# A change to a kernel

A Trainium2 kernel in raw Bass. Each change is traced through the code before it is run; then its result is given, and at the end why.

## The inputs

From the reference program:

~~~python
D_MODEL = 1024
BATCH = 1
SEQ = 2048
DEPTH = 1
DEC_BATCH = 8
DEC_SEQ = 1
PAST_LEN = 16384
PAGE_SIZE = 128
POOL_WIDTH = D_MODEL // 2
POOL_WINDOWS = (2, 4, 8, 16)
N_POOL_GROUPS = len(POOL_WINDOWS)
POOL_GROUP = POOL_WIDTH // N_POOL_GROUPS
POOL_BUF = max(POOL_WINDOWS) - 1
CONV_WIDTH = D_MODEL - POOL_WIDTH
CONV_K = 31
CONV_BUF = CONV_K - 1
D_MIX = POOL_WIDTH + CONV_WIDTH
D_IN = POOL_WIDTH + 2 * CONV_WIDTH
N_EXPERTS = 64
N_EXPERT_GROUPS = 8
TOPK_GROUPS = 4
TOP_K = 8
D_EXPERT = D_MODEL // 4
ROUTED_SCALE = 2.5
EXPERT_BLOCK = 128
EPS = 1e-6
kernel_name = "hybrid_pool_conformer_moe_adaln_step"
_drawn_inputs = setup_inputs
def setup_inputs(seed: int = 0) -> dict:
    key = jax.random.key(seed)
    ks = jax.random.split(key, 32)
    f32 = jnp.float32
    n = lambda k, shape, s: jax.random.normal(k, shape, f32) * s
    D = D_MODEL
    return {
        "x_prompt": n(ks[0], (BATCH, SEQ, D), 1.0),
        "x_sample": n(ks[1], (DEC_BATCH, DEC_SEQ, D), 1.0),
        "state_pool": n(ks[2], (DEPTH, DEC_BATCH, POOL_BUF, POOL_WIDTH), 1.0),
        "state_conv": n(ks[3], (DEPTH, DEC_BATCH, CONV_BUF, CONV_WIDTH), 1.0),
        "c_prompt": n(ks[4], (BATCH, D), 1.0),
        "c_sample": n(ks[5], (DEC_BATCH, D), 1.0),
        "w_ada": n(ks[6], (DEPTH, D, 6 * D), 0.5 * D ** -0.5),
        "b_ada": n(ks[7], (DEPTH, 6 * D), 0.01),
        "g_mix": 1.0 + n(ks[8], (DEPTH, D), 0.1),
        "w_in": n(ks[9], (DEPTH, D, D_IN), D ** -0.5),
        "w_pool": n(ks[10], (DEPTH, N_POOL_GROUPS, POOL_GROUP, POOL_GROUP), POOL_GROUP ** -0.5),
        "pool_scale": 1.0 + n(ks[11], (DEPTH, POOL_WIDTH), 0.1),
        "w_dw": n(ks[12], (DEPTH, CONV_K, CONV_WIDTH), CONV_K ** -0.5),
        "b_dw": n(ks[13], (DEPTH, CONV_WIDTH), 0.01),
        "ln_g": 1.0 + n(ks[14], (DEPTH, CONV_WIDTH), 0.1),
        "ln_b": n(ks[15], (DEPTH, CONV_WIDTH), 0.01),
        "w_out": n(ks[16], (DEPTH, D_MIX, D), D_MIX ** -0.5),
        "g_ffn": 1.0 + n(ks[17], (DEPTH, D), 0.1),
        "w_router": n(ks[18], (DEPTH, D, N_EXPERTS), D ** -0.5),
        "b_router": n(ks[19], (DEPTH, N_EXPERTS), 0.01),
        "w_gate": n(ks[20], (DEPTH, N_EXPERTS, D, D_EXPERT), D ** -0.5),
        "w_up": n(ks[21], (DEPTH, N_EXPERTS, D, D_EXPERT), D ** -0.5),
        "w_down": n(ks[22], (DEPTH, N_EXPERTS, D_EXPERT, D), D_EXPERT ** -0.5),
        "ws_gate": n(ks[23], (DEPTH, D, D_EXPERT), D ** -0.5),
        "ws_up": n(ks[24], (DEPTH, D, D_EXPERT), D ** -0.5),
        "ws_down": n(ks[25], (DEPTH, D_EXPERT, D), D_EXPERT ** -0.5),
        "w_ada_final": n(ks[26], (D, 2 * D), 0.5 * D ** -0.5),
        "b_ada_final": n(ks[27], (2 * D,), 0.01),
        "g_final": 1.0 + n(ks[28], (D,), 0.1),
    }
def setup_inputs(seed=0):
    import zlib
    import numpy as np
    out = dict(_drawn_inputs(seed))
    spreads = {}
    factors = {'b_dw': 7.062, 'ln_b': 23.045, 'b_ada_final': 4.337}
    for name, (base, spread) in spreads.items():
        noise = np.random.default_rng([zlib.crc32(name.encode()), seed]).standard_normal(out[name].shape)
        drawn = base * np.exp(spread * noise) if base else spread * noise
        out[name] = __import__('jax').numpy.asarray(drawn.astype(out[name].dtype))
    for name, factor in factors.items():
        out[name] = (out[name] * factor).astype(out[name].dtype)
    return out
~~~

## The kernel

This version passes the check below. Parts that the changes do not touch are left out, as marked.

~~~python
from contextlib import ExitStack, contextmanager
import concourse.bass as bass
from concourse import mybir
F32 = mybir.dt.float32
F32R = mybir.dt.float32r
BF16 = mybir.dt.bfloat16
I32 = mybir.dt.int32
U32 = mybir.dt.uint32
ACT = mybir.ActivationFunctionType
ALU = mybir.AluOpType
AX = mybir.AxisListType
ds = bass.ds
P = 128
D = 1024
KD = D // P
# ... lines 16 to 19 left out
NC = NS + 1
PW = 512
CH = PW // P
DIN = 3 * PW
ZC = DIN // P
POOLB, CONVB, TAPS = 15, 30, 31
NE, NG, TOPG, TOPK = 64, 8, 4, 8
# ... lines 27 to 31 left out
SUP = 256
TPS = SUP // P
NSUP = SEQ // SUP
NTILE = SEQ // P
# ... lines 36 to 41 left out
MAXB = (T * TOPK) // P + NE
NBT = MAXB + 7
NORD = NE + 1
BEGINS, GOES_ON, FLAGS = 1, 2, 4
UG, UD = KD, KE * D // 512
UW = UG + UD
FB = 4
# ... lines 49 to 55 stand in the diff
        self.base, self.n = 0, 0
    @property
    def now(self):
        return self.base + self.n
    def step(self, k=1):
        self.n += k
        return self.now
# ... lines 63 to 73 left out
class Goal:
    def __init__(self, eng, name, start, step):
        self.eng, self.by, self.reg = eng, step, eng.alloc_register(name)
        eng.reg_mov(self.reg, start)
    def wait(self, sem):
        self.eng.wait_ge(sem, self.reg)
        self.eng.reg_add(self.reg, self.reg, self.by)
def wait(eng, sem, value):
    if isinstance(value, int) and value <= 0:
        return
    eng.wait_ge(sem, value)
def program(nc, a, const, out):
    ctx = ExitStack()
    def sem(name):
        return ctx.enter_context(nc.semaphore(name))
    def sb(name, shape, dt=F32, stack=ctx):
        return stack.enter_context(nc.sbuf_tensor("b_" + name, shape, dt))
    def dram(name, shape, dt=F32):
        return nc.dram_tensor(name, shape, dt, kind="Internal").ap()
    def bank(name):
        return ctx.enter_context(nc.psum_tensor(name, [P, 512], F32))
    mod_d = dram("mod_d", (NC, 8 * D))
# ... lines 96 to 105 left out
    zbp, zb = pair("zb")
    lyp, (ly, ms) = pair("ly")
    mxp, mx = pair("mx")
    ident = sb("ident", [P, P]); ones = sb("ones", [P, P]); half = sb("half", [P, 1])
    btab = sb("btab", [1, 2, NBT], I32)
    ctab = sb("ctab", [1, NORD], I32)
    win = sb("win", [P, KD, DIN])
    stage = win[:].rearrange("p k n -> p (k n)").rearrange("p (u n) -> p u n", n=512)
    names = """const_in c_in small_in win_in wout_in state_in bc_in zero_st init_st edge_st xres_in x1_st h2_st smod_in
        dve_link pool_link w_ready w_st csig prep_pe prep_act c_ready mod_filled mod_drained mod1_t aff_ready bc_ready
        xt_filled h_filled tp_drained zp_filled zw_filled zl_filled z_drained ly_filled ly_drained
        mix_filled mix_drained lg_filled lg_drained rk_filled rk_drained xsq xms xrs xn_ready lnv lnr
        x1_ready x1_sq x1_ms x1_rs h2_ready a_ready a_taken d_ready conv_link m_ready pairs_ready
        pool_const dve_const sm_x sm_h sm_state sm_y edge_tp edge_ready
        cnt_filled cnt_ready row_in table_in tables_ready w_landed w_hi w_lo scatb gu_filled sg_ready hh_ready
        gx_filled gx_hi gx_lo ht_filled ht_hi ht_lo o_filled o_act o_dve frow_in fsam_in f_sum f_x f_sq f_ms f_rs f_aff f_y""".split()
    S = {n: sem(n) for n in names}
    for n in ("ada_in", "adab_in", "xin_in", "scat"):
        S[n] = [sem(f"{n}0"), sem(f"{n}1")]
    S["gath"] = [sem(f"gath{i}") for i in range(NX)]
    for n in ("fa_in", "fl_in", "hx_in", "fin_st"):
        S[n] = [sem(f"{n}{i}") for i in range(FB)]
    S["modrow_st"] = [sem(f"modrow_st{i}") for i in range(4)]
    front = ExitStack()
    def f(name, shape, dt=F32):
        return sb(name, shape, dt, front)
    tri = f("tri", [P, P])
    poolfix = f("poolfix", [P, CH, 16]); iota64 = f("iota64", [P, NE]); base17 = f("base17", [P, NE])
    thr = f("thr", [NE, EB]); uinc = f("uinc", [NE, NE])
    vecs = f("vecs", [24, P]); vecT = f("vecT", [P, 24]); dwr = f("dwr", [P, PW]); wdw = f("wdw", [P, CH, TAPS])
    router_b = f("router_b", [P, NE]); w_router = f("w_router", [P, KD, NE]); w_pool = f("w_pool", [P, CH, P])
    A1T = f("A1T", [P, KD, NC]); B1T = f("B1T", [P, KD, NC])
    g1b = f("g1b", [P, D]); A2b = f("A2b", [P, D]); B2b = f("B2b", [P, D])
    big = f("big", [P, 2, KD, 512])
    hT = f("hT", [P, KD, SUP])
    av = f("av", [P, CH, SUP]); a_buf = f("a_buf", [P, CH, CONVB + SUP]); u_buf = f("u_buf", [P, CH, POOLB + SUP])
    y = f("y", [P, CH, SUP]); dd = f("dd", [P, CH, SUP]); mixP = f("mixP", [P, CH, SUP]); mixC = f("mixC", [P, TPS, CH, P])
    sgt = f("sgt", [P, 2, SUP]); vv = f("vv", [P, 2, SUP]); pa = f("pa", [P, 2, POOLB + SUP])
    xin = [f("xin0", [P, D]), f("xin1", [P, D])]; xres = f("xres", [P, D]); x1b = f("x1b", [P, D]); h2 = f("h2", [P, D])
    h2T = f("h2T", [P, KD, P]); yn = f("yn", [P, PW]); junk = f("junk", [P, D], BF16)
    st = f("st", [P, 16]); bn6 = f("bn6", [P, 6]); bn2 = f("bn2", [P, 2])
    sg_r = f("sg_r", [P, TPS, NE]); sel = f("sel", [P, TPS, NE]); m8 = f("m8", [P, TPS * NG, 8])
    gsc = f("gsc", [P, TPS, NG + TOPG]); gm = f("gm", [P, TPS, 8]); grep = f("grep", [P, TPS, NG + TOPG])
    pen = f("pen", [P, TPS, NG]); rep = f("rep", [P, TPS, NE]); Mt = f("Mt", [P, TPS, NE]); Macc = f("Macc", [P, NE])
    prod = f("prod", [P, NS * TAPS]); wts = f("wts", [P, TPS, 1 + NE]); wsum = f("wsum", [P, 2, TPS])
    ri = f("ri", [P, 3, TPS, NE], I32); dst = f("dst", [P, TPS, NE]); dk = f("dk", [P, TPS, TOPK])
    rows = f("rows", [P, TPS, TOPK], I32); tokid = f("tokid", [P, TPS], I32)
# ... lines 153 to 161 stand in the diff
    late = ExitStack()
    full_c = sb("full_c", [P, CH, NS, TAPS], F32, late); full_p = sb("full_p", [P, CH, NS, POOLB + 1], F32, late)
    strow = [dwr, sb("strow1", [P, PW], F32, late), sb("strow2", [P, PW], F32, late)]
    xs = sb("xs", [NS, D], F32, late)
# ... lines 166 to 174 stand in the diff
    lt = g("lt", [P, NCOL], I32)
    xg = [g(f"xg{i}", [P, HW]) for i in range(NX)]
    xh = g("xh", [P, KD, P], F32R); xl = g("xl", [P, KD, P], F32R)
    sgx = [g("sgx0", [P, DE]), g("sgx1", [P, DE])]; hh = g("hh", [P, DE]); hth = g("hth", [P, KE, P], F32R); htl = g("htl", [P, KE, P], F32R)
    ob = [g(f"ob{i}", [P, D]) for i in range(NX)]
    gidx = [g(f"gidx{i}", [P, 1], I32) for i in range(NX)]; sidx = [g(f"sidx{i}", [P, 1], I32) for i in range(NX)]
    heavy = ExitStack()
    wh = sb("wh", [P, 2 * UW, 512], F32R, heavy)
    wl = sb("wl", [P, 2 * UW, 512], F32R, heavy)
    heavy.close()
    fin = ExitStack()
    sb("shared_wh", [P, UW, 512], F32, fin)
    fa = [sb(f"fa{i}", [P, D], F32, fin) for i in range(FB)]; fy = [sb(f"fy{i}", [P, D], F32, fin) for i in range(2)]
    sb("shared_wl", [P, UW, 512], F32, fin)
    fy += [sb(f"fy{i}", [P, D], F32, fin) for i in range(2, FB)]
    g2s, Bfs, Afs = (sb(n, [NS, D], F32, fin) for n in ("g2s", "Bfs", "Afs"))
    fjunk = sb("fjunk", [P, D], BF16, fin); fst = sb("fst", [P, 3, NTILE + 1], F32, fin)
# ... lines 192 to 200 left out
    ada_cols = [(w_ada, a["b_ada"], n * 512) for n in range(12)] + [(w_fin, b_fin, n * 512) for n in range(4)]
    mod_row = lambda m, r0, r1: mod_d[r0:r1, m * D:(m + 1) * D]
# ... lines 203 to 210 left out
    def _(sp):
# ... lines 212 to 215 left out
        sp.dma_start(c9[NS:NC, :], a["c_prompt"]).then_inc(S["c_in"], 16)
        for i, name in enumerate(("b_dw", "ln_g", "ln_b", "pool_scale")):
# ... lines 218 to 220 left out
        sp.dma_start(router_b[:], a["b_router"].to_broadcast([P, NE])).then_inc(S["small_in"], 16)
        sp.dma_start(w_router[:], a["w_router"][0].rearrange("(k p) n -> p k n", p=P)).then_inc(S["small_in"], 16)
        sp.dma_start(w_pool[:], a["w_pool"][0].rearrange("g c d -> c g d")).then_inc(S["small_in"], 16)
        def load_x(s, j):
            sp.dma_start(xin[j][:], x_p[ds(s * SUP + j * P, P), :]).then_inc(S["xin_in"][j], 16)
# ... lines 226 to 228 left out
                load_x(s, j)
        shared = [a["ws_gate"][0], a["ws_up"][0], a["ws_down"][0]]
        stage_gu = stage.rearrange("p (s u) (g n) -> p s u g n", s=2, g=2)
        stage_d = stage.rearrange("p (s u) n -> p s (u n)", s=2)[:, :, UG * 512:]
        def load_w(set_, gate, up, down):
            sp.dma_start(stage_gu[:, set_, 0:UG, 0, :], gate.rearrange("(k p) n -> p k n", p=P)).then_inc(S["w_landed"], 16)
            sp.dma_start(stage_gu[:, set_, 0:UG, 1, :], up.rearrange("(k p) n -> p k n", p=P)).then_inc(S["w_landed"], 16)
# ... lines 236 to 242 stand in the diff
            sp.dma_start(big[:, n % 2, :, :], w[:, :, c0:c0 + 512]).then_inc(S["ada_in"][n % 2], 16)
            if n >= 2:
                sp.wait_ge(S["mod_drained"], n - 1)
            sp.dma_start(mbias[:, n % 2, :], b[0:1, c0:c0 + 512].to_broadcast([NC, 512])).then_inc(S["adab_in"][n % 2], 16)
            if n >= 2:
                sp.dma_start(mod_d[:, (n - 2) * 512:(n - 1) * 512], mrow[:, (n - 2) % 4, :]).then_inc(S["modrow_st"][(n - 2) % 4], 16)
            if n == 1:
                load_x(0, 0)
                load_x(0, 1)
            if 4 <= n < 4 + KD:
                sp.dma_start(win[:, n - 4, :], a["w_in"][0, (n - 4) * P:(n - 3) * P, :]).then_inc(S["win_in"], 16)
            if n == 8:
                reload_x(1)
            if n == 5:
                sp.wait_ge(S["pool_const"], 4)
                sp.dma_start(hf_d[T:T + P, 0:D], x1b[:]).then_inc(S["zero_st"], 16)
                sp.dma_start(hf_d[T:T + P, D:HW], x1b[:, 0:HW - D]).then_inc(S["zero_st"], 16)
                lists = list_d.rearrange("(p c) w -> p (c w)", p=P)
# ... lines 261 to 274 stand in the diff
        sp.dma_start(h2[:], a["g_ffn"].to_broadcast([P, D])).then_inc(S["bc_in"], 16)
        sp.dma_start(acc_d.rearrange("(t p) n -> p t n", p=P),
                     x1b[:, :].unsqueeze(1).to_broadcast([P, TROWS // P, D])).then_inc(S["zero_st"], 16)
        sp.wait_ge(S["init_st"], 32)
        sp.wait_ge(S["mod1_t"], 1)
        sp.dma_start(xs[:], x_s).then_inc(S["state_in"], 16)
        sp.dma_start(strow[0][0:NS * POOLB, :], a["state_pool"][0].rearrange("b t c -> (b t) c")).then_inc(S["state_in"], 16)
# ... lines 282 to 316 left out
        sp.wait_ge(S["w_landed"], 48)
        load_w(1, *expert(1))
        step(NSUP, False, True)
        sp.wait_ge(S["xt_filled"], 2 * NTILE)
        sp.dma_start(biota, const["biota"]).then_inc(S["row_in"], 16)
        sp.dma_start(xin[1][0:NS, :], a["g_ffn"].to_broadcast([NS, D])).then_inc(S["xin_in"][1], 16)
        sp.wait_ge(S["h2_ready"], NTILE)
# ... lines 324 to 329 stand in the diff
        sp.dma_start(out[3][0, 0], edge[0:CONVB, 1, :]).then_inc(S["edge_st"], 16)
        sp.dma_start(out[4][0, :, POOLB - 1, :], edge[0:NS, 2, :]).then_inc(S["edge_st"], 16)
# ... lines 332 to 342 stand in the diff
            load_w(set_, *weights)
        sp.wait_ge(S["tables_ready"], 1)
        next_w(2, 0, expert(2))
        with sp.Fori(0, (NORD - 5) // 2) as q:
            next_w(2 * q + 3, 1, expert(2 * q + 3))
            next_w(2 * q + 4, 0, expert(2 * q + 4))
        next_w(NE - 1, 1, expert(NE - 1))
# ... lines 350 to 352 left out
        def load_hf(i):
            sp.dma_start(hx[i % FB], hf_d[ds(i * P, P), 0:D]).then_inc(S["hx_in"][i % FB], 16)
        def load_acc(i):
            nt = rows_of(i)
            sp.dma_start(fa[i % FB][0:nt, :], acc_d[ds(i * P, nt), :]).then_inc(S["fa_in"][i % FB], 16)
        def load_x1(i):
# ... lines 359 to 364 stand in the diff
        load_hf(2)
        load_hf(3)
        sp.wait_ge(S["w_lo"], UW * NORD)
        load_hf(4)
        load_hf(5)
        for i in range(FB):
# ... lines 371 to 391 left out
    def _(pool):
# ... lines 393 to 412 left out
        def diff(s, g_, first, post):
# ... lines 414 to 417 left out
            for lev in range(g_ + 1):
                sh_ = 1 << lev
                o = pa[:, lev % 2, 0:n - sh_]
                chain(G.tensor_tensor(o, cur[:, sh_:n], cur[:, 0:n - sh_], ALU.add))
                cur, n = pa[:, lev % 2, :], n - sh_
            mean = pa[:, (g_ + 1) % 2, 0:SUP]
# ... lines 424 to 428 left out
            chain(G.tensor_tensor(dd[:, g_, :], mean, u_buf[:, g_, POOLB:POOLB + SUP], ALU.subtract))
            G.tensor_copy(u_buf[:, g_, 0:POOLB], u_buf[:, g_, SUP:SUP + POOLB]).then_inc(S["d_ready"], 1)
        def amul(s, j, post):
# ... lines 432 to 435 left out
            G.tensor_tensor(av[:, j, :], sgt[:, j % 2, :], vv[:, j % 2, :], ALU.mult).then_inc(S["a_ready"], 1)
# ... lines 437 to 487 left out
        scatter(NSUP - 2)
        x1_power(lt_i.now, NS)
        scatter(NSUP - 1)
        scatter(NSUP, 1, NS)
        pool.wait_ge(S["scat"][0], 16 * TOPK * (NSUP + 1))
        pool.wait_ge(S["scat"][1], 16 * TOPK * NSUP)
        def gather(b, j):
            G.indirect_dma_start(xg[j][:], None, hf_d, bass.IndirectOffsetOnAxis(ap=gidx[j][:, 0:1], axis=0)).then_inc(S["gath"][j], 16)
        front_stored(pool)
        pool.wait_ge(S["tables_ready"], 1)
        pool.wait_ge(S["table_in"], 16)
        def ids(b, dst_):
            col = pool.value_load(btab[0:1, 0, ds(b, 1)], min_val=0, max_val=PADCOL)
            G.tensor_copy(dst_[:], lt[:, ds(col, 1)]).then_inc(S["pool_link"], 1)
            linked.wait(S["pool_link"])
        for b in range(NX):
            ids(b, gidx[b])
            gather(b, b)
# ... lines 506 to 510 left out
        def turn(q, half):
            for h in range(2):
# ... lines 513 to 522 left out
                G.indirect_dma_start(acc_d, bass.IndirectOffsetOnAxis(ap=sidx[i][:, 0:1], axis=0),
                                     ob[i][:], None, compute_op=ALU.add).then_inc(S["scatb"], 16)
# ... lines 525 to 533 left out
        for i in range(NTILE + 1):
# ... lines 535 to 538 left out
            G.tensor_tensor(fy[i % FB][0:nt, :], fa[i % FB][0:nt, :], B, ALU.add).then_inc(S["f_y"], 1)
    @block.scalar
    def _(act):
# ... lines 542 to 546 left out
        A.copy(cT[:].rearrange("p k c -> p (k c)"), ly[:, 0:KD * NC]).then_inc(S["prep_act"], 1)
# ... lines 548 to 556 left out
        def x_square(j, count):
            act.wait_ge(S["xin_in"][j], 16 * count)
            square(xin[j], st[:, j:j + 1], S["xsq"])
        def xt_drain(j):
            n = xt.now
            for h in range(2):
                act.wait_ge(S["xt_filled"], 2 * n + h + 1)
                for kk in range(4):
                    k = 4 * h + kk
                    last = A.activation(hT[:, k, j * P:(j + 1) * P], tp[h][:, kk * P:(kk + 1) * P], ACT.Identity,
                                        scale=A1T[:, k, NS:NC], bias=B1T[:, k, NS:NC])
                last.then_inc(S["tp_drained"], 1)
            xt.step(); tpu.step()
        def pool_drain(nt=SUP):
            for g_ in range(CH):
                act.wait_ge(S["zp_filled"], zp.step())
                A.activation(mixP[:, g_, 0:nt], zb[z.n % 2][:, 0:nt], ACT.Copy, scale=vecT[:, 12 + g_:13 + g_]).then_inc(S["z_drained"], 1)
                z.step()
        def win_drain(s, first, part):
            for g_ in range(CH if part == 0 else 0):
# ... lines 577 to 579 left out
                A.copy(u_buf[:, g_, POOLB:POOLB + SUP], zb[z.n % 2][:, 0:SUP]).then_inc(S["z_drained"], 1)
                z.step()
            for j in ((0,) if part == 0 else (1, 2, 3)):
# ... lines 583 to 585 left out
                A.activation(sgt[:, j % 2, :], zb[z.n % 2][:, 0:SUP], ACT.Sigmoid).then_inc(S["z_drained"], 1)
                z.step()
                act.wait_ge(S["zw_filled"], wn.step())
                A.copy(vv[:, j % 2, :], zb[z.n % 2][:, 0:SUP]).then_inc(S["z_drained"], 1)
                z.step()
        def ln_drain(j, nt=P):
            act.wait_ge(S["zl_filled"], ti.now + j + 1)
            for c in range(CH):
                last = A.activation(mixC[:, j, c, 0:nt], zb[z.n % 2][:, c * P:c * P + nt], ACT.Silu,
# ... lines 595 to 658 left out
        zv = zb[z.n % 2][:, 0:ZC * NS].rearrange("p (c t) -> p c t", c=ZC)
# ... lines 660 to 663 left out
        for i in range(3):
            act.wait_ge(S["edge_tp"], i + 1)
            src = zb[z.n % 2][:].rearrange("p (c r) -> p c r", c=CH)
# ... lines 667 to 681 left out
        for i, n in enumerate((POOLB, CONVB, NS, NS)):
            act.wait_ge(S["edge_tp"], 4 + i)
            A.copy(edge[0:n, i, :], zb[z.n % 2][0:n, :]).then_inc(S["edge_ready"], 1)
# ... lines 685 to 689 left out
        def silu(b, j):
            act.wait_ge(S["gu_filled"], b + 1)
            A.activation(sgx[j][:], zb[j][:, 0:DE], ACT.Silu).then_inc(S["sg_ready"], 1)
# ... lines 693 to 698 left out
            A.copy(hth[:].rearrange("p k t -> p (k t)"), ly[:, 0:DE]).then_inc(S["ht_hi"], 1)
        def word_of(b):
            return act.value_load(btab[0:1, 1, ds(b, 1)], min_val=0, max_val=WORDS - 1)
        def next_buffer(word):
            return ((word >> 2 & 1)) * -1 + 1
        def round_w(sn, units):
            for u in units:
# ... lines 706 to 711 stand in the diff
        round_w(0, range(UG, UW))
        silu(0, 0)
        gx(1)
        act.wait_ge(S["w_landed"], 96)
        round_w(1, range(UG))
        ht(0)
        round_w(1, range(UG, UW))
        def turn(q, half):
            for h in range(2):
# ... lines 721 to 730 left out
                A.copy(ob[i][:, 0:512], mx[0][:]).then_inc(S["o_act"], 1)
# ... lines 732 to 758 left out
    def _(dve):
        V = nc.vector
# ... lines 761 to 771 left out
        dve.wait_ge(S["c_in"], 32)
        V.tensor_tensor(c9[:], c9[:], cs9[:], ALU.mult).then_inc(S["c_ready"], 1)
        def mod_drain(n):
            dve.wait_ge(S["mod_filled"], n + 1)
            dve.wait_ge(S["adab_in"][n % 2], 16 * (n // 2 + 1))
            if n >= 4:
                dve.wait_ge(S["modrow_st"][n % 4], 16 * (n // 4))
# ... lines 779 to 784 stand in the diff
        dve.wait_ge(S["prep_act"], 2)
        V.tensor_copy(B1T[:].rearrange("p k c -> p (k c)"), tp[0][:, 0:KD * NC]).then_inc(S["aff_ready"], 1)
        for k in range(KD):
            last = V.tensor_scalar(A1T[:, k, :], tp[0][:, (KD + k) * NC:(KD + k + 1) * NC], 1.0, vecT[:, 16 + k:17 + k], ALU.add, ALU.mult)
        last.then_inc(S["aff_ready"], 1)
        def xn_ms(j, nt=P):
            dve.wait_ge(S["xsq"], xt.now + 1)
            V.tensor_scalar(st[0:nt, 2 + j:3 + j], st[0:nt, j:j + 1], 1.0 / D, EPS, ALU.mult, ALU.add).then_inc(S["xms"], 1)
            xt.step()
        def xn(j, n, nt=P):
            dve.wait_ge(S["xrs"], n)
            V.tensor_scalar(xin[j][0:nt, :], xin[j][0:nt, :], st[0:nt, 4 + j:5 + j], None, ALU.mult).then_inc(S["xn_ready"], 1)
        def take(p, first):
# ... lines 798 to 800 left out
            V.tensor_copy(a_buf[:, :, CONVB:CONVB + SUP], av[:]).then_inc(S["a_taken"], 1)
        def conv(p, first, prev):
            dve.wait_ge(S["a_taken"], p + 1)
            if not first:
                dve.wait_ge(S["ly_filled"], ti.now)
                dve.wait_ge(S["mix_drained"], 2 * ti.now)
            for n in range(2):
                for k in range(TAPS):
# ... lines 809 to 812 left out
                    for c in (2 * n, 2 * n + 1):
                        win_, sum_ = a_buf[:, c, k:k + SUP], mx[n][:, (c % 2) * SUP:(c % 2 + 1) * SUP]
                        if k == 0:
                            ins = V.tensor_scalar(sum_, win_, wdw[:, c, 0:1], vecT[:, c:c + 1], ALU.mult, ALU.add)
                        else:
                            dve.wait_ge(S["conv_link"], cv.now - 1)
                            o = y[:, c, :] if k == TAPS - 1 else sum_
                            ins = V.scalar_tensor_tensor(o, win_, wdw[:, c, k:k + 1], sum_, ALU.mult, ALU.add)
                        ins.then_inc(S["conv_link"], 1)
                        cv.step()
        def norm(i, nt=P):
# ... lines 824 to 826 left out
            V.tensor_scalar(st[0:nt, 6:7], bn2[0:nt, 1:2], EPS, None, ALU.add).then_inc(S["lnv"], 1)
            dve.wait_ge(S["lnr"], i + 1)
            V.tensor_scalar(yn[0:nt, :], ly[0:nt, :], bn2[0:nt, 0:1], st[0:nt, 7:8], ALU.subtract, ALU.mult).then_inc(S["ly_drained"], 1)
        def residual(i, first, nt=P):
            if not first:
                dve.wait_ge(S["x1_st"], 16 * i)
            for n in range(2):
                dve.wait_ge(S["mix_filled"], 2 * i + n + 1)
                V.tensor_tensor(x1b[0:nt, n * 512:(n + 1) * 512], mx[n][0:nt, :], g1b[0:nt, n * 512:(n + 1) * 512],
                                ALU.mult).then_inc(S["mix_drained"], 1)
            dve.wait_ge(S["mix_drained"], 2 * i + 2)
            dve.wait_ge(S["xres_in"], 16 * i + 16)
            V.tensor_tensor(x1b[0:nt, :], x1b[0:nt, :], xres[0:nt, :], ALU.add).then_inc(S["x1_ready"], 1)
        def mixer_ms(i, nt=P):
            dve.wait_ge(S["x1_sq"], i + 1)
            V.tensor_scalar(st[0:nt, 9:10], st[0:nt, 8:9], 1.0 / D, EPS, ALU.mult, ALU.add).then_inc(S["x1_ms"], 1)
        def mixer_in(i, first, nt=P):
# ... lines 844 to 848 left out
            V.tensor_tensor(h2[0:nt, :], h2[0:nt, :], B2b[0:nt, :], ALU.add).then_inc(S["h2_ready"], 1)
        def route(lg, group, tiles=TPS, nt=P):
# ... lines 851 to 853 left out
            chain(V.tensor_tensor(sel[n, w], sg_r[n, w], router_b[n].unsqueeze(1).to_broadcast([nt, tiles, NE]), ALU.add))
# ... lines 855 to 858 left out
            chain(V.tensor_tensor(gsc[n, w, 0:NG], m8_[:, :, :, 0], m8_[:, :, :, 1], ALU.add))
# ... lines 860 to 867 left out
            chain(V.tensor_tensor(sel8, sel8, pen_.unsqueeze(2).to_broadcast([nt, tiles * NG, 8]), ALU.add))
# ... lines 869 to 877 left out
            chain(V.tensor_reduce(wsum[n, 0, w], rep[n, w], AX.X, ALU.add))
# ... lines 879 to 883 left out
        def slots(group, tiles=TPS, nt=P):
# ... lines 885 to 887 left out
            for t in range(tiles):
                chain(V.tensor_tensor(Macc[n, :], Macc[n, :], Mt[n, t], ALU.add))
# ... lines 890 to 892 left out
            chain(V.scalar_tensor_tensor(dst[n, w], ri[n, 1, w], float(NCOL), ri[n, 2, w], ALU.mult, ALU.add))
            chain(V.tensor_tensor(dst[n, w], dst[n, w], base17[n, :].unsqueeze(1).to_broadcast([nt, tiles, NE]), ALU.add))
# ... lines 895 to 899 left out
            chain(V.tensor_scalar(tokid[:], tokid[:], float(SUP), None, ALU.add))
# ... lines 901 to 932 left out
            mixer_ms(i)
            mixer_in(i, False)
        def bcast(gain, nt=P, sem_=None):
            dve.wait_ge(S["bc_in"], 64)
            chain(V.scalar_tensor_tensor(A2b[0:nt, :], A2b[0:nt, :], 1.0, gain[0:nt, :], ALU.add, ALU.mult))
        for j in range(TPS):
# ... lines 939 to 945 stand in the diff
        dve.wait_ge(S["prep_act"], 3)
        dve.wait_ge(S["pool_const"], 7)
        for r in range(2):
            for j in range(TPS):
                xn_ms(j)
            for j in range(TPS):
# ... lines 952 to 965 left out
        V.tensor_tensor(hT[:, :, 0:NS], xsT[:], B1T[:, :, 0:NS], ALU.add).then_inc(S["sm_h"], 1)
# ... lines 967 to 974 left out
        for c in range(CH):
            w = 2 << c
            pc = prod[:].rearrange("p (b t) -> p b t", b=NS)
            chain(V.tensor_tensor(pc, full_c[:, c], wdw[:, c, :].unsqueeze(1).to_broadcast([P, NS, TAPS]), ALU.mult))
            chain(V.tensor_reduce(ysm[:, c, :], pc, AX.X, ALU.add))
            chain(V.tensor_scalar(ysm[:, c, :], ysm[:, c, :], vecT[:, c:c + 1], None, ALU.add))
            chain(V.tensor_reduce(dsm[:, c, :], full_p[:, c, :, 16 - w:16], AX.X, ALU.add))
# ... lines 982 to 987 left out
        chain(V.scalar_tensor_tensor(A2b[0:NS, :], A2b[0:NS, :], 1.0, xin[1][0:NS, :], ALU.add, ALU.mult))
# ... lines 989 to 999 left out
        V.tensor_reduce(nb[:], nbt[:], AX.X, ALU.add).then_inc(S["cnt_ready"], 1)
        dve.wait_ge(S["cnt_filled"], 2)
        chain(V.tensor_copy(ccum[:], ms[0:NE, 0:1]))
        V.memset(ctab[0:1, 0:1], 0)
        chain(V.tensor_copy(ctab[0:1, 1:NORD], ms[0:1, NE:2 * NE]))
        dve.wait_ge(S["row_in"], 16)
# ... lines 1006 to 1015 stand in the diff
        chain(V.tensor_copy(s_, zb[0][0:1, 0:NBT]))
        V.tensor_scalar(t3, e_, float(NE), par, ALU.is_ge, ALU.mult)
        chain(V.scalar_tensor_tensor(t2, e_, float(LB), cb, ALU.mult, ALU.add))
        chain(V.tensor_tensor(t2, t2, s_, ALU.subtract))
        chain(V.tensor_tensor(t2, t2, t3, ALU.subtract))
        chain(V.tensor_scalar(btab[0:1, 0, :], t2, float(PADCOL), None, ALU.min))
        V.tensor_scalar(t2, e_, float(NE), None, ALU.is_lt)
        chain(V.tensor_tensor(t5[:, 1:NBT], e_[:, 1:NBT], e_[:, 0:NBT - 1], ALU.subtract))
        chain(V.tensor_scalar(t6, t5, -1.0, 1.0, ALU.mult, ALU.add))
        chain(V.tensor_tensor(t4[:, 1:NBT - 1], t6[:, 1:NBT - 1], t5[:, 0:NBT - 2], ALU.mult))
        chain(V.tensor_tensor(t6[:, 1:NBT - 1], t5[:, 1:NBT - 1], t5[:, 2:NBT], ALU.mult))
        chain(V.tensor_tensor(t4[:, 1:NBT - 1], t4[:, 1:NBT - 1], t6[:, 1:NBT - 1], ALU.add))
        chain(V.scalar_tensor_tensor(t4, t4, 2.0, t5, ALU.mult, ALU.add))
        chain(V.tensor_tensor(t4, t4, t2, ALU.mult))
        V.scalar_tensor_tensor(btab[0:1, 1, :], e_, float(FLAGS), t4, ALU.mult, ALU.add).then_inc(S["tables_ready"], 1)
# ... lines 1031 to 1036 left out
        def hidden(b, j, i, word):
            own = (word >> 2)
            dve.wait_ge(S["sg_ready"], b + 1)
            V.scalar_tensor_tensor(hh[:], sgx[j][:], xg[i][:, ds(D + own, 1)], zb[j][:, DE:2 * DE], ALU.mult, ALU.mult).then_inc(S["hh_ready"], 1)
# ... lines 1041 to 1048 left out
        rounded = Goal(dve, "dve_rounded", 2 * UW + 1, 1)
        def rest_w(sn, units):
            for u in units:
                if isinstance(sn, int):
                    dve.wait_ge(S["w_hi"], UW * sn + u + 1)
                else:
                    rounded.wait(S["w_hi"])
# ... lines 1056 to 1061 stand in the diff
        hidden(0, 0, 0, word_of(0))
        gx(1)
        rest_w(1, range(UG))
        ht(0)
        rest_w(1, range(UG, UW))
        def turn(q, half):
            for h in range(2):
# ... lines 1069 to 1078 left out
                V.tensor_copy(ob[i][:, 512:1024], mx[1][:]).then_inc(S["o_dve"], 1)
# ... lines 1080 to 1090 left out
        def f_hidden(i):
            dve.wait_ge(S["ht_filled"], first + i)
            dve.wait_ge(S["sg_ready"], first + (i + 1))
            V.tensor_tensor(hh[:], sgx[i % 2][:], zb[i % 2][:, DE:2 * DE], ALU.mult).then_inc(S["hh_ready"], 1)
        def summed(i):
# ... lines 1096 to 1098 left out
            for h in range(2):
                half_ = slice(h * 512, (h + 1) * 512)
                last = V.tensor_tensor(fa[i % FB][0:nt, half_], mx[h][0:nt, :], fa[i % FB][0:nt, half_], ALU.add)
            last.then_inc(S["f_sum"], 1)
        def gated(i):
# ... lines 1104 to 1107 left out
            V.tensor_tensor(fa[i % FB][0:nt, :], fa[i % FB][0:nt, :], fl[i % FB][0:nt, :], ALU.add).then_inc(S["f_x"], 1)
        def mean(i):
            nt = P if i < NTILE else NS
            dve.wait_ge(S["f_sq"], i + 1)
            V.tensor_scalar(fst[0:nt, 1, i:i + 1], fst[0:nt, 0, i:i + 1], 1.0 / D, EPS, ALU.mult, ALU.add).then_inc(S["f_ms"], 1)
# ... lines 1113 to 1117 left out
        for t in range(EB):
# ... lines 1119 to 1122 left out
            if t == 0:
                dve.wait_ge(S["frow_in"], 64)
                chain(V.scalar_tensor_tensor(Afb, Afb, 1.0, gfb, ALU.add, ALU.mult))
            if t == 1:
                dve.wait_ge(S["fsam_in"], 48)
                chain(V.scalar_tensor_tensor(Afs[:], Afs[:], 1.0, gfb[0:NS, :], ALU.add, ALU.mult))
# ... lines 1129 to 1139 left out
    def _(pe):
        M = nc.tensor
        tpu, z, xt, ti, kd = Tally(), Tally(), Tally(), Tally(), Tally()
        pe.wait_ge(S["const_in"], 128)
        pe.wait_ge(S["c_ready"], 1)
        for k in range(KD):
            last = M.transpose(ly[:, k * NC:(k + 1) * NC], c9[:, k * P:(k + 1) * P], ident[0:NC, 0:NC])
        last.then_inc(S["prep_pe"], 1)
        pe.wait_ge(S["small_in"], 144)
        M.transpose(ms[:, 0:24], vecs[:], ident[0:24, 0:24])
        for c in range(CH):
            last = M.transpose(ms[:, 32 + c * TAPS:32 + (c + 1) * TAPS], dwr[0:TAPS, c * P:(c + 1) * P], ident[0:TAPS, 0:TAPS])
        last.then_inc(S["prep_pe"], 1)
        def mod(n):
# ... lines 1154 to 1161 stand in the diff
            for h in range(2):
                wait(pe, S["tp_drained"], 2 * u + h - 1)
                for kk in range(4):
                    k = 4 * h + kk
                    last = M.transpose(tp[h][:, kk * P:kk * P + nt], src[0:nt, k * P:(k + 1) * P], ident[0:nt, 0:nt])
                last.then_inc(done, 1)
            tpu.step()
# ... lines 1169 to 1171 left out
        def zbank():
            wait(pe, S["z_drained"], z.now - 1)
            b = zb[z.n % 2]
            z.step()
            return b
        def pool_mm(p, src, nt):
            for g_ in range(CH):
                b = zbank()
                M.matmul(b[:, 0:nt], w_pool[:, g_, :], src[:, g_, 0:nt], start=True, stop=True).then_inc(S["zp_filled"], 1)
        def w_in_mm(part):
            order = list(range(CH)) + [c for j in range(CH) for c in (2 * CH + j, CH + j)]
            for m in order[:CH + 2] if part == 0 else order[CH + 2:]:
                b = zbank()
                for k in range(KD):
                    last = M.matmul(b[:, 0:SUP], win[:, k, m * P:(m + 1) * P], hT[:, k, :], start=(k == 0), stop=(k == KD - 1))
                last.then_inc(S["zw_filled"], 1)
        def y_T(i, src, c0, nt=P):
            wait(pe, S["ly_drained"], i)
            for c in range(CH):
                last = M.transpose(ly[0:nt, c * P:(c + 1) * P], src[:, c, c0:c0 + nt], ident[:])
            last.then_inc(S["ly_filled"], 1)
        def yn_T(i, nt=P):
            pe.wait_ge(S["ly_drained"], i + 1)
            b = zbank()
            for c in range(CH):
                last = M.transpose(b[:, c * P:c * P + nt], yn[0:nt, c * P:(c + 1) * P], ident[0:nt, 0:nt])
            last.then_inc(S["zl_filled"], 1)
        def w_out_pool(i, j, n, zn, nt=P):
            pe.wait_ge(S["z_drained"], zn)
            wait(pe, S["mix_drained"], 2 * i - 1 + n)
            for k in range(CH):
                M.matmul(mx[n][0:nt, :], mixP[:, k, j * P:j * P + nt], big[:, n, k, :], start=(k == 0), stop=False)
        def w_out_conv(j, n, zn, nt=P):
            pe.wait_ge(S["z_drained"], zn)
            for k in range(CH, KD):
                last = M.matmul(mx[n][0:nt, :], mixC[:, j, k - CH, 0:nt], big[:, n, k, :], start=False, stop=(k == KD - 1))
            last.then_inc(S["mix_filled"], 1)
# ... lines 1209 to 1211 left out
        def logits(i, nt=P):
# ... lines 1213 to 1215 left out
            for k in range(KD):
                last = M.matmul(ms[0:nt, 0:NE], h2T[:, k, 0:nt], w_router[:, k, :], start=(k == 0), stop=(k == KD - 1))
            last.then_inc(S["lg_filled"], 1)
        def ranks(lg, tiles=TPS, nt=P):
# ... lines 1220 to 1223 left out
            for t in range(tiles):
                o = ms[0:nt, (1 + t) * NE:(2 + t) * NE]
                M.matmul(o, ones[:, 0:nt], Macc[:], start=True, stop=False)
                for before in range(t):
                    M.matmul(o, ones[0:nt, 0:nt], Mt[0:nt, before], start=False, stop=False)
                last = M.matmul(o, tri[0:nt, 0:nt], Mt[0:nt, t], start=False, stop=True)
            last.then_inc(S["rk_filled"], 1)
            kd.step()
        def step(s, has_in, has_next, has_post, has_late):
            i, z_pool = ti.now, z.now + CH
            if has_post:
                pe.wait_ge(S["d_ready"], CH * s)
                pool_mm(s - 1, dd, SUP)
# ... lines 1237 to 1244 left out
            if has_next:
                xT_(xin[0])
# ... lines 1247 to 1251 left out
            if has_next:
                xT_(xin[1])
# ... lines 1254 to 1272 left out
        for n in range(4):
            mod(n)
        pe.wait_ge(S["mod_drained"], 4)
        for m in range(2):
            for k in range(KD):
                src = mrow[:, 2 * m + k // 4, (k % 4) * P:(k % 4 + 1) * P]
                last = M.transpose(tp[0][:, (m * KD + k) * NC:(m * KD + k + 1) * NC], src, ident[0:NC, 0:NC])
        last.then_inc(S["mod1_t"], 1)
# ... lines 1281 to 1289 stand in the diff
        step(1, True, True, True, False)
        step(2, True, True, True, True)
        with rolled(pe, NSUP - 4, {tpu: 2 * TPS, z: CH + ZC + TPS, xt: TPS, ti: TPS, kd: 1}) as i:
            step(i + 3, True, True, True, True)
        step(NSUP - 1, True, False, True, True)
        xT_(xs, NS)
        pe.wait_ge(S["sm_h"], 1)
        b = zbank()
        for m in range(ZC):
            for k in range(KD):
                last = M.matmul(b[:, m * NS:(m + 1) * NS], win[:, k, m * P:(m + 1) * P], hT[:, k, 0:NS], start=(k == 0), stop=(k == KD - 1))
        last.then_inc(S["zw_filled"], 1)
        pe.wait_ge(S["state_in"], 64)
        for i, nr in enumerate((NS * POOLB, 4 * CONVB, 4 * CONVB)):
            b = zbank()
            for c in range(CH):
                last = M.transpose(b[:, c * P:c * P + nr], strow[i][0:nr, c * P:(c + 1) * P], ident[0:nr, 0:nr])
# ... lines 1307 to 1320 left out
        for i, (t, c0, n) in enumerate(edges):
# ... lines 1322 to 1325 left out
            b = zb[z.n % 2]
            z.step()
            for c in range(CH):
                last = M.transpose(b[0:n, c * P:(c + 1) * P], t[:, c, c0:c0 + n], ident[:])
            last.then_inc(S["edge_tp"], 1)
        pe.wait_ge(S["edge_ready"], 4)
        ranks(NTILE)
# ... lines 1333 to 1338 stand in the diff
        M.matmul(ms[0:NE, 0:1], uinc[:], nb[:], start=True, stop=True)
        M.matmul(ms[0:1, NE:2 * NE], nb[:], uinc[:], start=True, stop=True).then_inc(S["cnt_filled"], 1)
# ... lines 1341 to 1346 stand in the diff
            terms = [t for (xh_, xl_), (wh_, wl_) in pairs_ for t in ((xh_, wh_), (xh_, wl_), (xl_, wh_))]
            for n, (lhs, rhs) in enumerate(terms):
                last = M.matmul(o, lhs, rhs, start=(first and n == 0), stop=(final and n == len(terms) - 1))
            return last
        def unit(sl, u):
            return [t[:, ds(sl * UW + u, 1), :].rearrange("p s n -> p (s n)") for t in (wh, wl)]
        def gx(b, j, n, landed=S["gath"], src=xg):
            pe.wait_ge(landed[j], n)
            for h in range(2):
                wait(pe, S["gx_lo"], 2 * b + h - 1)
                for kk in range(4):
                    k = 4 * h + kk
                    last = M.transpose(tp[h][:, kk * P:(kk + 1) * P], src[j][:, k * P:(k + 1) * P], ident[:])
# ... lines 1360 to 1363 left out
        def gate_up(b, j, sl, o):
# ... lines 1365 to 1367 left out
            for h in range(2):
                if h == 1:
                    pe.wait_ge(S["w_lo"], o * UW + UG)
                ks = range(h * KD // 2, (h + 1) * KD // 2)
                last = split_mm(zb[j][:], [((xh[:, k, :], xl[:, k, :]), unit(sl, k)) for k in ks], h == 0, h == 1)
            last.then_inc(S["gu_filled"], 1)
        def down(b, sl, o, summed=0):
# ... lines 1375 to 1381 left out
            for n in range(2):
                last = split_mm(mx[n][:], [((hth[:, k, :], htl[:, k, :]), unit(sl, UG + 2 * k + n)) for k in range(KE)])
            last.then_inc(S["o_filled"], 1)
        def ht(b):
            pe.wait_ge(S["hh_ready"], b + 1)
            for k in range(KE):
                last = M.transpose(ly[:, k * P:(k + 1) * P], hh[:, k * P:(k + 1) * P], ident[:])
# ... lines 1389 to 1394 left out
        def turn(q, half):
            for h in range(2):
                b, j, i = 4 * q + 2 * half + 1 + h, (1 + h) % 2, (2 * half + 2 + h) % NX
                sl_d, o_d = place_of(b - 1)
                sl_g, o_g = place_of(b + 1)
                gx(b + 1, i, 16 * q + 16 * (1 + half))
# ... lines 1401 to 1406 stand in the diff
            with pe.If(4 * q + 4 < nblk):
                turn(q + 1, 0)
            with pe.If(4 * q + 6 < nblk):
                turn(q + 1, 1)
        turns = (nblk + 1) // 2
        first = turns * 2
# ... lines 1413 to 1427 left out
def constants():
# ... lines 1429 to 1432 left out
    b = np.arange(NBT)
    return {
# ... lines 1435 to 1442 left out
        "biota": np.ascontiguousarray(np.broadcast_to(b.astype(f), (NE, NBT))),
    }
def kernel(**inputs):
# ... lines 1446 to 1456 left out
    out = [nc.dram_tensor(f"out_{i}", s, F32, kind="ExternalOutput").ap() for i, s in enumerate(_OUTS)]
# ... lines 1458 to 1460 left out
~~~

## The check

Each version is built for the chip and then run in the instruction-level simulator with its race detector on. The run must end, and the outputs must be finite and agree with the reference within bounds. A version can fail by a data race, a semaphore race, a deadlock, NaN or inf, wrong values, a read of memory that it has not written, or a refusal by the build. The simulator fills memory that was never written with NaN and refuses most reads of bytes that still belong to an earlier tile. The race detector takes semaphore waits and drains, with what follows from them, as order. Queue order serves between TensorE's matmuls and transposes, except in the row-tile case below; on another engine it does not order a compute instruction's write after an earlier compute instruction's read, whatever the distance. It also counts as data races, when nothing orders them, two engines on one PSUM bank and 32-partition quadrant, reads included; two matmuls from different row tiles of one tiling mode into one bank and quadrant; and two Pool instructions in which different Q7 cores both read or both write the same 16 partitions, the cores being counted from each operand's start partition. A wait on an engine's compute instruction covers its earlier compute instructions. Most reads of SBUF or PSUM bytes last written under another tensor's name are refused, padding included.

## Change 1, to the kernel above

~~~diff
--- before.py
+++ after.py
@@ -49,7 +49,7 @@
 NX = 4
 WORDS = FLAGS * NE + 1
 NTURN = (MAXB - 1) // 4
-SBLK = 16
+SBLK, FBLK = 16, 13
 CREP = NE * LB // 16
 class Tally:
     def __init__(self):
@@ -153,9 +153,9 @@
     usm = f("usm", [P, CH, NS]); asm = f("asm", [P, CH, NS]); gsm = f("gsm", [P, CH, NS])
     ysm = f("ysm", [P, CH, NS]); dsm = f("dsm", [P, CH, NS]); xsT = f("xsT", [P, KD, NS])
     cnt = f("cnt", [NE, 1]); nb = f("nb", [NE, 1]); ccum = f("ccum", [NE, 1]); nbt = f("nbt", [NE, EB])
+    cT = f("cT", [P, KD, NC])
     early = ExitStack()
     c9, cs9 = (t[0:NC].rearrange("p c t -> p (c t)") for t in (dd, y))
-    cT = sb("cT", [P, KD, NC], F32, early)
     mrow = sb("mrow", [NC, 4, 512], F32, early); mbias = sb("mbias", [NC, 2, 512], F32, early)
     lpad = sb("lpad", [P, CREP], I32, early); lsh = sb("lsh", [P, EB + 1], I32, early)
     early.close()
@@ -166,9 +166,12 @@
     edge = hT[:].rearrange("p k t -> p (k t)").rearrange("p (o c) -> p o c", o=4)
     late.close()
     front.close()
-    by_x, by_w = xin[0][:], big[:].rearrange("p h k n -> p (h k n)")
+    by_x, by_a, by_y = xin[0][:], av[:].rearrange("p c t -> p (c t)"), y[:].rearrange("p c t -> p (c t)")
+    lrow = [t[0:NC].rearrange("p c t -> p (c t)")[:, h * 512:(h + 1) * 512] for t, h in ((mixP, 0), (mixP, 1), (dd, 0))]
+    lbias = [t[0:NC].rearrange("p o t -> p (o t)")[:, 0:512] for t in (sgt, vv, pa)]
     biota = by_x[0:NE, 0:NBT]; par = by_x[0:1, NBT:NBT + 1]; pari = by_x[0:1, NBT + 1:NBT + 2].bitcast(I32)
-    tabf = by_w[0:1, 0:7 * NBT].rearrange("p (r b) -> p r b", r=7); amat = by_w[0:NE, 7 * NBT:8 * NBT]
+    tabf = [t[0:1, r * NBT:(r + 1) * NBT] for t, n in ((by_a, 5), (by_y, 2)) for r in range(n)]
+    amat = by_y[0:NE, 2 * NBT:3 * NBT]
     moe = ExitStack()
     def g(name, shape, dt=F32):
         return sb(name, shape, dt, moe)
@@ -236,7 +239,14 @@
             sp.dma_start(stage_d[:, set_].rearrange("p (k n) -> p k n", k=KE), down.rearrange("(k p) n -> p k n", p=P)).then_inc(S["w_landed"], 16)
         def expert(e):
             return [a[n][0].rearrange("e d n -> (e d) n")[ds(e * r, r), :] for n, r in (("w_gate", D), ("w_up", D), ("w_down", DE))]
-        for n in range(SBLK):
+        def last_mod(n):
+            w, b, c0 = ada_cols[n]
+            sp.dma_start(big[:, n % 2, :, :], w[:, :, c0:c0 + 512]).then_inc(S["ada_in"][n % 2], 16)
+            sp.dma_start(lbias[n - FBLK], b[0:1, c0:c0 + 512].to_broadcast([NC, 512])).then_inc(S["adab_in"][n % 2], 16)
+        def last_row(n):
+            sp.wait_ge(S["mod_drained"], n + 1)
+            sp.dma_start(mod_d[:, n * 512:(n + 1) * 512], lrow[n - FBLK]).then_inc(S["modrow_st"][n % 4], 16)
+        for n in range(FBLK):
             w, b, c0 = ada_cols[n]
             if n >= 2:
                 sp.wait_ge(S["mod_filled"], n - 1)
@@ -261,14 +271,14 @@
                 sp.dma_start(lists[:, 0:SHCOL].rearrange("p (r c) -> p r c", r=16),
                              lpad[:].unsqueeze(1).to_broadcast([P, 16, CREP])).then_inc(S["init_st"], 16)
                 sp.dma_start(lists[:, SHCOL:NCOL], lsh[:]).then_inc(S["init_st"], 16)
-        for n in (SBLK - 2, SBLK - 1):
+        for n in (FBLK - 2, FBLK - 1):
             sp.wait_ge(S["mod_drained"], n + 1)
             sp.dma_start(mod_d[:, n * 512:(n + 1) * 512], mrow[:, n % 4, :]).then_inc(S["modrow_st"][n % 4], 16)
-        sp.wait_ge(S["mod_filled"], SBLK)
+        sp.wait_ge(S["mod_filled"], FBLK)
         for n in range(2):
             sp.dma_start(big[:, n, :, :], a["w_out"][0].rearrange("(k p) n -> p k n", p=P)[:, :, n * 512:(n + 1) * 512]).then_inc(S["wout_in"], 16)
-        for q in S["modrow_st"]:
-            sp.wait_ge(q, 4 * SBLK)
+        for i, q in enumerate(S["modrow_st"]):
+            sp.wait_ge(q, 16 * len(range(i, FBLK, 4)))
         sp.dma_start(g1b[:], mod_row(MOD_G1, NS, NC).to_broadcast([P, D])).then_inc(S["bc_in"], 16)
         sp.dma_start(B2b[:], mod_row(MOD_SH2, NS, NC).to_broadcast([P, D])).then_inc(S["bc_in"], 16)
         sp.dma_start(A2b[:], mod_row(MOD_SC2, NS, NC).to_broadcast([P, D])).then_inc(S["bc_in"], 16)
@@ -324,6 +334,9 @@
         for m, t in ((MOD_G1, g1b), (MOD_SH2, B2b), (MOD_SC2, A2b)):
             sp.dma_start(t[0:NS, :], mod_row(m, 0, NS)).then_inc(S["smod_in"], 16)
         tile_io(x_s, NS, NSUP - 1)
+        sp.wait_ge(S["mix_filled"], 2 * NTILE + 2)
+        last_mod(FBLK)
+        last_mod(FBLK + 1)
         weights_io(NSUP, 1, NS)
         sp.wait_ge(S["edge_ready"], 4)
         sp.dma_start(out[2][0, 0], edge[0:POOLB, 0, :]).then_inc(S["edge_st"], 16)
@@ -332,11 +345,15 @@
         sp.dma_start(out[5][0, :, CONVB - 1, :], edge[0:NS, 3, :]).then_inc(S["edge_st"], 16)
         front_stored(sp)
         sp.wait_ge(S["zero_st"], 48)
+        sp.wait_ge(S["mod_filled"], FBLK + 1)
+        last_mod(FBLK + 2)
         sp.wait_ge(S["scat"][0], 16 * TOPK * (NSUP + 1))
         sp.wait_ge(S["scat"][1], 16 * TOPK * NSUP)
         sp.wait_ge(S["cnt_ready"], 1)
         sp.wait_ge(S["cnt_filled"], 2)
         sp.dma_start(lt[:], list_d.rearrange("(p c) w -> p (c w)", p=P)).then_inc(S["table_in"], 16)
+        for n in range(FBLK, SBLK):
+            last_row(n)
         def next_w(n, set_, weights):
             sp.wait_ge(S["w_lo"], UW * (n - 1))
             sp.wait_ge(S["w_landed"], 48 * n)
@@ -359,6 +376,8 @@
             nt = rows_of(i)
             sp.dma_start(fl[i % FB][0:nt, :], x1_d[ds(i * P, nt), :]).then_inc(S["fl_in"][i % FB], 16)
         sp.wait_ge(S["w_lo"], UW * NE)
+        for q in S["modrow_st"]:
+            sp.wait_ge(q, 4 * SBLK)
         for m, t in ((MOD_G2, g2b), (MOD_SHF, Bfb), (MOD_SCF, Afb)):
             sp.dma_start(t, mod_row(m, NS, NC).to_broadcast([P, D])).then_inc(S["frow_in"], 16)
         sp.dma_start(gfb, a["g_final"].rearrange("(o n) -> o n", o=1).to_broadcast([P, D])).then_inc(S["frow_in"], 16)
@@ -706,6 +725,8 @@
                 A.copy(wh[:, ds(sn * UW + u, 1), :], stage[:, ds(sn * UW + u, 1), :]).then_inc(S["w_hi"], 1)
         landed = Goal(act, "act_landed", 3 * 48, 48)
         front_stored(act)
+        for q in S["modrow_st"]:
+            act.wait_ge(q, 4 * SBLK)
         act.wait_ge(S["w_landed"], 48)
         round_w(0, range(UG))
         gx(0)
@@ -779,6 +800,10 @@
                 if n < 8:
                     dve.wait_ge(S["mod1_t"], 1)
             V.tensor_tensor(mrow[:, n % 4, :], zb[n % 2][0:NC, :], mbias[:, n % 2, :], ALU.add).then_inc(S["mod_drained"], 1)
+        def last_drain(n):
+            dve.wait_ge(S["mod_filled"], n + 1)
+            dve.wait_ge(S["adab_in"][n % 2], 16 * (n // 2 + 1))
+            V.tensor_tensor(lrow[n - FBLK], mx[n % 2][0:NC, :], lbias[n - FBLK], ALU.add).then_inc(S["mod_drained"], 1)
         for n in range(4):
             mod_drain(n)
         dve.wait_ge(S["mod1_t"], 1)
@@ -939,7 +964,7 @@
             xn_ms(j)
         for j in range(TPS):
             xn(j, j + 1)
-        for n in range(4, SBLK):
+        for n in range(4, FBLK):
             mod_drain(n)
         dve.wait_ge(S["const_in"], 128)
         dve.wait_ge(S["small_in"], 144)
@@ -1006,10 +1031,12 @@
         V.tensor_scalar(amat[:], biota[:], ccum[:, 0:1], None, ALU.is_ge).then_inc(S["cnt_ready"], 1)
         chain(V.tensor_single_scalar(pari, ctab[0:1, NE:NE + 1], 1, ALU.bitwise_and))
         V.tensor_copy(par, pari)
+        last_drain(FBLK)
+        last_drain(FBLK + 1)
         dve.wait_ge(S["cnt_filled"], 3)
-        e_, s_, cb = tabf[0:1, 0, :], tabf[0:1, 1, :], biota[0:1, :]
-        t2, t3, t4 = tabf[0:1, 2, :], tabf[0:1, 3, :], tabf[0:1, 4, :]
-        t5, t6 = tabf[0:1, 5, :], tabf[0:1, 6, :]
+        e_, s_, cb = tabf[0], tabf[1], biota[0:1, :]
+        t2, t3, t4 = tabf[2], tabf[3], tabf[4]
+        t5, t6 = tabf[5], tabf[6]
         V.tensor_copy(e_, ms[0:1, 0:NBT])
         V.memset(t4, 0.0)
         V.memset(t5, 0.0)
@@ -1056,6 +1083,7 @@
                 at = ds(sn * UW + u, 1)
                 V.tensor_tensor(wl[:, at, :], stage[:, at, :], wh[:, at, :].bitcast(F32), ALU.subtract).then_inc(S["w_lo"], 1)
         front_stored(dve)
+        last_drain(FBLK + 2)
         rest_w(0, range(UG))
         gx(0)
         rest_w(0, range(UG, UW))
@@ -1154,8 +1182,9 @@
             pe.wait_ge(S["ada_in"][n % 2], 16 * (n // 2 + 1))
             if n >= 2:
                 pe.wait_ge(S["mod_drained"], n - 1)
+            o = zb[n % 2] if n < FBLK else mx[n % 2]
             for k in range(KD):
-                last = M.matmul(zb[n % 2][0:NC, :], cT[:, k, :], big[:, n % 2, k, :], start=(k == 0), stop=(k == KD - 1))
+                last = M.matmul(o[0:NC, :], cT[:, k, :], big[:, n % 2, k, :], start=(k == 0), stop=(k == KD - 1))
             last.then_inc(S["mod_filled"], 1)
         def rows_T(src, nt, done):
             u = tpu.now
@@ -1281,9 +1310,9 @@
         pe.wait_ge(S["aff_ready"], 2)
         for j in range(TPS):
             xT_(xin[j])
-        for n in range(4, SBLK):
+        for n in range(4, FBLK):
             mod(n)
-        pe.wait_ge(S["mod_drained"], SBLK)
+        pe.wait_ge(S["mod_drained"], FBLK)
         pe.wait_ge(S["win_in"], 16 * KD)
         step(0, True, True, False, False)
         pe.wait_ge(S["wout_in"], 32)
@@ -1333,6 +1362,9 @@
         h_T(NTILE, NS)
         logits(NTILE, NS)
         ranks(NTILE + 1, 1, NS)
+        pe.wait_ge(S["mix_drained"], 2 * NTILE + 2)
+        mod(FBLK)
+        mod(FBLK + 1)
         pe.wait_ge(S["pairs_ready"], NSUP + 1)
         M.matmul(ms[0:NE, 0:1], Macc[:], ones[:, 0:1], start=True, stop=True).then_inc(S["cnt_filled"], 1)
         pe.wait_ge(S["cnt_ready"], 1)
@@ -1341,6 +1373,8 @@
         pe.wait_ge(S["cnt_ready"], 2)
         M.matmul(ms[0:1, 0:NBT], ones[0:NE, 0:1], amat[:], start=True, stop=True)
         M.matmul(zb[0][0:1, 0:NBT], nb[:], amat[:], start=True, stop=True).then_inc(S["cnt_filled"], 1)
+        pe.wait_ge(S["mod_drained"], SBLK - 1)
+        mod(FBLK + 2)
         pe.wait_ge(S["tables_ready"], 1)
         nblk = pe.value_load(ctab[0:1, NE:NE + 1], min_val=NE, max_val=MAXB)
         def split_mm(o, pairs_, first=True, final=True):
@@ -1401,6 +1435,7 @@
                 down(b - 1, sl_d, o_d)
                 ht(b)
                 gate_up(b + 1, 1 - j, sl_g, o_g)
+        pe.wait_ge(S["mod_drained"], SBLK)
         turn(0, 0)
         turn(0, 1)
         with pe.Fori(0, NTURN) as q:
~~~

### Trace

1. Hunks in order.
- `SBLK, FBLK = 16, 13`: column blocks 13, 14, 15 leave the front loop.
- `cT` moves from `early` to `front` (288 bytes per partition).
- Views: `by_w` on `big` goes. `tabf` lies on `av` and `y`, `amat` on `y`, `lrow` on `mixP`, `mixP`, `dd`, and `lbias` on `sgt`, `vv`, `pa`.
- SP: `last_mod`, `last_row`, loop bounds, `modrow_st` waits, two `last_mod` after a `mix_filled` wait, the third after `front_stored(sp)`, the rows after the `lt` load.
- ACT: a `modrow_st` wait before `round_w`.
- DVE: `last_drain` (13, 14) before the tables, (15) before `rest_w`.
- PE: `mod` writes `mx` for n >= 13. 13 and 14 come before the counts, 15 after them, and `mod_drained` 16 is awaited before `turn(0, 0)`.

2. Counts. `modrow_st[i]` in the front receives len(range(i,13,4)) = 4, 3, 3, 3 stores, and the new wait asks 16 times that. Rows 13, 14, 15 go to queues 1, 2, 3, so each reaches 64 = `4 * SBLK`. `ada_in[1]` for n=13 needs 16*7: blocks 1,3,...,13 are seven. n=14 needs 16*8 on index 0, n=15 needs 16*8 on index 1. All of these agree.

3. Does the order deadlock? SP waits `mix_filled` 2*16+2 = 34, PE's last w_out group, which precedes `mod(13)` on PE. `mod(13)` needs `mod_drained` 12 and `mod(14)` needs 13, both from the front. DVE reaches `last_drain(13)` after `amat`, which needs `cnt_filled` 2, posted by PE after `mod(14)`. PE then posts `cnt_filled` 3 and waits `mod_drained` 15, which DVE gives before its own wait for 3. SP waits `mod_filled` 14 for block 15, then issues `lt`, then waits `mod_drained` 16, which DVE gives after `front_stored(dve)`. No cycle shows in the printed lines.

4. PSUM. `mod(13)` writes `mx[1]` and `mod(14)` writes `mx[0]`, after PE's wait for `mix_drained` 34. `mod(15)` writes `mx[1]` after `mod_drained` 15, so the drain of 13 is over. `last_drain` takes one PSUM input and one SBUF input, so it stays within the Trainium skill's limit of one PSUM tensor input (PSUM page). `lrow` and `lbias` start at partition 0.

5. Old contents of the borrowed front tensors. `big` held w_out, and the `mix_filled` wait closes its reads. `sgt` and `vv` were last read by Pool's `amul`, before the `a_ready` that the last conv took, which precedes `mix_filled` 34. `pa` ends with `d_ready`, awaited by PE before `pool_mm`. `tabf` and `amat`: 5*199 = 995 words in `av` (1024), 3*199 = 597 in `y`. The sample-path lines left out might touch these; nothing printed does.

6. The opposite direction: which later tensors share bytes with the front tensors now used longer? `front.close()` comes before `moe`, so `moe` starts at the base of `front`. The sizes are printed without gaps in both stacks.
Front, as bare sums of the sizes with alignment padding left out: tri 512, poolfix 768, iota64 1024, base17 1280, thr 1348 (EB = 17), uinc 1604, vecs 2116, vecT 2212, dwr 4260, wdw 4756, router_b 5012, w_router 7060, w_pool 9108, A1T and B1T 9684, three D rows 21972, `big` 21972 to 54740. Hence `big[:, 0]` is 21972 to 38356 and `big[:, 1]` 38356 to 54740. Further on: dd from 80036, mixP from 84132, sgt from 92324, cT near 135180.
Moe, again as bare sums, with the constants taken as the code implies (NCOL = 64*18 + 18 = 1170, HW = 1024 + 65 = 1089): lt 4680, xg to 22104, xh and xl to 30296, sgx 32344, hh 33368, hth and htl 35416, ob 35416 to 51800, `gidx` 51800 to 51816, `sidx` 51832, `wh` 51832 to 100984, `wl` 100984 to 150136. The space itself stays well below the limit.

7. Are `wh` and `wl` safe? ACT writes `wh` only after all `modrow_st` at 64, so the lrow stores are read out and `lbias` and `mod(15)` are done. DVE writes `wl` (over cT) after `last_drain(15)`, which waits `mod_filled` 16. Both close. `xh`, `xl`, `hth` and `ob` follow these engines' own waits. `lt` covers 0 to 4680, outside `big`, `mixP` and `dd`. `xg` reaches a little way into `big[:, 0]`, whose last reader, `mod(14)`, is drained by DVE before the `tables_ready` that Pool awaits.

8. Is `gidx` safe? By these sums its 16 bytes at 51800 lie 13444 bytes into `big[:, 1]`, in slice k = 6. The margins are about 13 KB below and 3 KB above, so padding or a slightly different NCOL does not move it out. Block 15 uses `big[:, 15 % 2]` = `big[:, 1]`: the DMA of `last_mod(15)` writes it and `mod(15)` reads it.
Pool writes `gidx` in `G.tensor_copy(dst_[:], lt[:, ds(col, 1)])` for b = 0..3. Its waits are `front_stored(pool)`, `tables_ready` 1 and `table_in` 16.
- `tables_ready` comes from DVE after `cnt_filled` 3 and `last_drain(14)`. PE posts `cnt_filled` 3 before `mod(15)`, and `last_drain(15)` follows `tables_ready` on DVE. It gives no order with `mod(15)`.
- `table_in` comes from the `lt` DMA, issued after `last_mod(15)` on the same SP queue. It says nothing about PE's read of that block in `mod(15)`.
- `front_stored` is left out, but SP calls it before issuing `last_mod(15)`. A shared body waiting for block 15 would hang SP, so it cannot give that order.
- Pool's earlier waits concern scatters, which do not depend on block 15.

9. So Pool's write of `gidx` is unordered against PE's reads of k = 6 in `mod(15)`. The detector works by order, not by timing, so a late Pool does not help. Before the change `big` was finished by `tables_ready`, because only DVE's tables and `amat` used it. The waits added to ACT, DVE and PE have no counterpart on Pool.

10. Remaining places. `Bfb` and `Afb` loads follow the `modrow_st` 64 wait. PE's `turn` and `gate_up` follow later waits. The `lrow` stores are read under the names that DVE wrote.

11. Weighing: the counts, banks and wait order hold, but Pool has no wait that covers the third late block while `gidx` shares bytes with `big[:, 1]`. The expected failure is a data race between Pool's `gidx` write and the TensorE read of that block. Wrong values would only be a consequence of it. The remaining doubt is the stack-like reuse of addresses and the constants not printed.

Verdict before the run: it fails with a data race (chance of passing: 8 in 100).

### Result

The version failed with a semaphore race.

~~~text
SemaphoreRace: DVE (I-7838) waits for semaphore $200 adab_in1 >= 112, which can be met by SP (I-344) (incremented it to 112) and also by SP (I-361) (incremented it to 128): on hardware the wait may pass after either.
~~~

## Trying a fix

In the message, 112 is the count that `last_drain(FBLK)` on DVE asks of `adab_in1` for block 13, 16 * (13 // 2 + 1). The SP increment to 112 is the bias load of `last_mod(FBLK)`; the one to 128 is that of `last_mod(FBLK + 2)`. Before the latter, SP waits only for `mod_filled` 14, which covers the weights counted by `ada_in`, not the bias increment. So, for the detector, block 15's increment follows neither DVE's wait nor the increment of block 13's bias. SP has to wait for that bias first; a wait for `mod_drained` 14 would also do, but would hold SP for DVE. Steps 8 and 9 show a second missing wait: Pool writes `gidx` over `big[:, 1]` without order against block 15. Pool therefore needs `mod_filled` 16.

~~~diff
--- before.py
+++ after.py
@@ -347,4 +347,5 @@
         sp.wait_ge(S["zero_st"], 48)
         sp.wait_ge(S["mod_filled"], FBLK + 1)
+        sp.wait_ge(S["adab_in"][FBLK % 2], 16 * (FBLK // 2 + 1))
         last_mod(FBLK + 2)
         sp.wait_ge(S["scat"][0], 16 * TOPK * (NSUP + 1))
@@ -516,4 +517,5 @@
         pool.wait_ge(S["tables_ready"], 1)
         pool.wait_ge(S["table_in"], 16)
+        pool.wait_ge(S["mod_filled"], SBLK)
         def ids(b, dst_):
             col = pool.value_load(btab[0:1, 0, ds(b, 1)], min_val=0, max_val=PADCOL)
~~~

The increment to 128 is now issued after SP has seen 112, so it follows the increments that DVE counts. `mod_filled` 16 puts Pool's `gidx` writes and gathers after the load and the matmuls of block 15. Neither wait closes a cycle: block 13's bias is already issued, and `mod(FBLK + 2)` needs no gather. No space or count changes. The remaining risk is another overlap of the borrowed front tensors in lines left out. Chance of passing: 80 in 100.

The patched version passed the check.

The run bears out the patch, though not on a chip, and it cures the fault. "SP waits only for `mod_filled` 14" is too narrow: SP also waits, among others, in `front_stored(sp)` and for `zero_st` 48; none of those waits covers the increment of block 13's bias for the detector. Pool's first gathers give up their overlap with block 15. No run tested Pool's wait alone, and "Steps 8 and 9 show" rests on inferred constants, so that race is likely, not proven. The late blocks stay late.

## Why change 1 failed

An increment that a wait for at least a count did not count is harmless when it is ordered after that wait, or after the increments that the wait counted. The simulator's message states the hazard, and the late bias load satisfied neither condition.

In the passing kernel the bias load of block n followed `sp.wait_ge(S["mod_drained"], n - 1)`, so DVE had already drained block n-2, the one before it on the same semaphore.

Whether a run on a chip could go wrong here is not shown. The Trainium skill's DMA page says that two DMAs in flight on one semaphore can let the earlier wait pass before its data has landed, because the later DMA's early increments fill the count. No chip run of this kernel is shown.

The trace in hindsight. Step 2 stopped short. Its totals are right, but "n=13 needs 16*7" is counted there for `ada_in`, on which PE waits; it never took up `adab_in`, and ended "All of these agree" without asking which increments can be pending when DVE waits. Step 3 even noted "SP waits `mod_filled` 14 for block 15", but used it only for deadlock. Step 11 then said that the counts and the wait order hold, which is false for the bias semaphore, and named a data race as the expected failure.

The front loop's `mod_drained` wait before each bias load from block 2 on, absent before `last_mod(FBLK + 2)`, was the contrast to notice in the printed lines.

Step 5 also skipped the earlier readers of `mixP` and `dd` under `lrow`; the `mix_filled` 34 that precedes the late blocks covers the printed w_out reads of `mixP`.

The race on `gidx` in steps 8 and 9 is not what the message names. It is likely real, though its addresses rest partly on constants inferred from the code. The patched version orders Pool after block 15 in any case, so its pass neither confirms nor refutes that race.

To carry over. When DMA loads that share a semaphore are moved, check for each wait that the next increment is issued only after that very wait has passed, or after the increments it counts have been seen; a count from another engine shows it only if it is itself ordered after one of these.
